# A change to a kernel

A Trainium2 kernel in raw Bass. Each change is traced through the code before it is run; then its result is given, and at the end why.

## The inputs

From the reference program:

~~~python
D_MODEL = 1024
BATCH = 1
SEQ = 1024
DEPTH = 2
N_MIX = 2
N_RWKV = (DEPTH + 1) // 2
N_ATTN = DEPTH // 2
N_VRES = max(N_RWKV - 1, 0)
RWKV_HEAD = 64
RWKV_HEADS = D_MODEL // RWKV_HEAD
DECAY_LORA = 64
ICLR_LORA = 64
VRES_LORA = 32
GATE_LORA = 128
GN_EPS = 64e-5
HEAD_DIM = 64
N_Q_HEADS = D_MODEL // HEAD_DIM
N_KV_HEADS = 4
GROUP = N_Q_HEADS // N_KV_HEADS
QKV_DIM = (N_Q_HEADS + 2 * N_KV_HEADS) * HEAD_DIM
WINDOW = 128
BLOCK = 128
ROPE_THETA = 500000.0
ROPE_DIM = HEAD_DIM // 4
D_FF = ((8 * D_MODEL // 3 + 255) // 256) * 256
RMS_EPS = 1e-6
kernel_name = "hybrid_rwkv7_swa_sink_swiglu_sandwich"
_drawn_inputs = setup_inputs
def setup_inputs(seed: int = 0) -> dict:
    key = jax.random.key(seed)
    ks = iter(jax.random.split(key, 40))
    D, H, N = D_MODEL, RWKV_HEADS, RWKV_HEAD
    nrm = lambda shape, scale: scale * jax.random.normal(next(ks), shape, jnp.float32)
    return {
        "x": nrm((BATCH, SEQ, D), 1.0),
        "norm_g": 1.0 + nrm((DEPTH, 4, D), 0.05),
        "rwkv_x_mix": jax.random.uniform(next(ks), (N_RWKV, 6, D), jnp.float32),
        "rwkv_w_rkv": nrm((N_RWKV, 3, D, D), D ** -0.5),
        "rwkv_w0": jax.random.uniform(next(ks), (N_RWKV, D), jnp.float32, -6.5, -1.5),
        "rwkv_w1": nrm((N_RWKV, D, DECAY_LORA), D ** -0.5),
        "rwkv_w2": nrm((N_RWKV, DECAY_LORA, D), 0.1 * DECAY_LORA ** -0.5),
        "rwkv_a0": nrm((N_RWKV, D), 0.1),
        "rwkv_a1": nrm((N_RWKV, D, ICLR_LORA), D ** -0.5),
        "rwkv_a2": nrm((N_RWKV, ICLR_LORA, D), 0.5 * ICLR_LORA ** -0.5),
        "rwkv_v0": 1.0 + nrm((N_VRES, D), 0.1),
        "rwkv_v1": nrm((N_VRES, D, VRES_LORA), D ** -0.5),
        "rwkv_v2": nrm((N_VRES, VRES_LORA, D), 0.5 * VRES_LORA ** -0.5),
        "rwkv_g1": nrm((N_RWKV, D, GATE_LORA), D ** -0.5),
        "rwkv_g2": nrm((N_RWKV, GATE_LORA, D), GATE_LORA ** -0.5),
        "rwkv_k_k": 0.85 + nrm((N_RWKV, D), 0.05),
        "rwkv_k_a": 1.0 + nrm((N_RWKV, D), 0.05),
        "rwkv_r_k": -0.04 + nrm((N_RWKV, H, N), 0.05),
        "rwkv_lnx_w": 1.0 + nrm((N_RWKV, D), 0.05),
        "rwkv_lnx_b": nrm((N_RWKV, D), 0.02),
        "rwkv_w_o": nrm((N_RWKV, D, D), D ** -0.5),
        "attn_w_qkv": nrm((N_ATTN, D, QKV_DIM), D ** -0.5),
        "attn_b_qkv": nrm((N_ATTN, QKV_DIM), 0.02),
        "attn_sinks": nrm((N_ATTN, N_Q_HEADS), 1.0),
        "attn_w_o": nrm((N_ATTN, N_Q_HEADS * HEAD_DIM, D), (N_Q_HEADS * HEAD_DIM) ** -0.5),
        "attn_b_o": nrm((N_ATTN, D), 0.02),
        "ffn_w_gate_up": nrm((DEPTH, D, 2 * D_FF), D ** -0.5),
        "ffn_w_down": nrm((DEPTH, D_FF, D), D_FF ** -0.5),
    }
def setup_inputs(seed=0):
    import zlib
    import numpy as np
    out = dict(_drawn_inputs(seed))
    spreads = {}
    factors = {'rwkv_w1': 8.0, 'rwkv_w2': 8.0, 'attn_sinks': 6.84}
    for name, (base, spread) in spreads.items():
        noise = np.random.default_rng([zlib.crc32(name.encode()), seed]).standard_normal(out[name].shape)
        drawn = base * np.exp(spread * noise) if base else spread * noise
        out[name] = __import__('jax').numpy.asarray(drawn.astype(out[name].dtype))
    for name, factor in factors.items():
        out[name] = (out[name] * factor).astype(out[name].dtype)
    return out
~~~

## The kernel

This version passes the check below. Parts that the changes do not touch are left out, as marked.

~~~python
from contextlib import ExitStack
import numpy as np
import concourse.bass as bass
from concourse import mybir
F32 = mybir.dt.float32
F32R = mybir.dt.float32r
ALU = mybir.AluOpType
ACT = mybir.ActivationFunctionType
AX_X = mybir.AxisListType.X
LN_EXP = "natural_log_exp_and_others"
P = 128
D = 1024
T = 1024
KT = D // P
HALF = 512
D_FF = 2816
FG = D_FF // (2 * P)
HD = 64
C = 64
NHP = D // P
DECAY = float(np.exp(-0.5))
RMS_EPS = 1e-6
GN_EPS = 64e-5
SCALE = HD ** -0.5
NKV = 4
NB = T // P
LN_SHIFT = 17
N_RKV, N_LORA, N_WO = 0, 24, 27
N_F0 = N_WO + 8
N_QKV = N_F0 + 6 * FG
N_AO = N_QKV + 12
N_F1 = N_AO + 8
N_ALL = N_F1 + 6 * FG
MIX_LAST = (7, 15, 23, 24, 25)
G0, MIX, W0, A0, KK, KA, RK, LNW, LNB = 0, 64, 112, 120, 128, 136, 144, 152, 160
BQKV, BO, SINK, EPS_RMS, EPS_GN, KSH = 168, 180, 188, 204, 205, 206
NPAR = 207
def shape_constants():
# ... lines 39 to 47 left out
    rst = np.tile((np.arange(HALF) % C != 0).astype(np.float32), (P, 1))
# ... lines 49 to 69 left out
def build_program(nc, xT, wt, par, lora2, cbase, crw, cat, out):
    ctx = ExitStack()
    with ctx:
        def keep(stack, name, shape, dt=F32):
            return stack.enter_context(nc.sbuf_tensor(name, shape, dt))
        def sem(name):
            return ctx.enter_context(nc.semaphore(name))
# ... lines 77 to 87 left out
        ps = ctx.enter_context(nc.psum_tensor("ps", [P, 4, T], F32))
# ... lines 89 to 115 left out
        TT = [[keep(s_b, f"TT{a}{g}", [P, 2, 2, P]) for g in range(2)] for a in range(2)]
# ... lines 117 to 123 left out
        SA = [keep(s_b, f"SA{g}", [P, P]) for g in range(2)]
        S = keep(s_b, "S", [P, P])
        SP = keep(s_b, "SP", [P, P])
# ... lines 127 to 136 left out
        msk = [ca[:, 2 * T + P + 256 * i:2 * T + P + 256 * i + 256] for i in range(2)]
        sc = keep(s_c, "sc", [P, 3, T])
        pT = keep(s_c, "pT", [P, 2, 4 * P])
        st = keep(s_c, "st", [P, 3, 6, 4])
# ... lines 141 to 143 left out
        rkv_d = nc.dram_tensor("rkv_scratch", [3, NHP, P, T], F32).ap()
        x_d = nc.dram_tensor("x_scratch", [P, KT, T], F32).ap()
# ... lines 146 to 166 left out
        e_ready = sem("E_ready")
        rhs_full, rhs_sbr, sa_full, sa_sbr, ds_full, s_ready = (sem(n) for n in (
            "rhs_full", "rhs_copied", "sa_full", "sa_copied", "chunk_done", "state_ready"))
        l_in, lg_in, r_in, k_in = sem("l2_loaded"), sem("l2g_loaded"), sem("r_loaded"), sem("k_loaded")
        v_in = [sem("v_loaded0"), sem("v_loaded1")]
        zw_f, za_f, mean_f, ss_f, var_f, g_f, bon_f = (sem(n + "_full") for n in ("zw", "za", "mean", "ss", "var", "g", "bonus"))
        zw_e, za_e, mean_e, ss_e, var_e, g_e, bon_e = (sem(n + "_read") for n in ("zw", "za", "mean", "ss", "var", "g", "bonus"))
        ksq_r, s_r, sm_r, P_r, ssm_r, rinv_r, prep_done, rk_r, sp_ready = (sem(n) for n in (
            "key_square", "decay_sum", "decay_sum_prev", "decays", "ss_clamped", "key_rnorm", "prep_done", "rk_ready", "state_decayed"))
        y_sb, yc_r, ysq_r, yrs_r, z_r, zhi_r, z_ready = (sem(n) for n in (
# ... lines 177 to 187 left out
            def __init__(self, eng, s):
                self.eng, self.s, self.n, self.r = eng, s, 0, 0
            def link(self, ins):
                self.n += 1
                ins.then_inc(self.s, 1)
                self.eng.wait_ge(self.s, self.r + self.n)
        def bank(b):
            return ps[:, b // 2, (b % 2) * HALF:(b % 2) * HALF + HALF]
        def halves():
            return [(0, HALF), (HALF, T)]
        def inv_bank(s, g):
            return (2 * s + g) % 3
        def prior(s, g):
            e = 2 * s + g
            if e >= 3:
                return (e - 3) // 2, (e - 3) % 2, 0
            e = {0: 27, 1: 25, 2: 26}[e]
            return e // 2, e % 2, 1
        def xs(kt):
            return (tmp if kt % 4 < 2 else sqb)[:, kt % 2, :]
        def wait_x(eng, n):
            eng.wait_ge(x_odd if n % 2 else x_ready, n // 2 + 1)
# ... lines 210 to 228 left out
        def _(pool):
# ... lines 230 to 233 left out
            def lo_part(b, kt):
                pool.wait_ge(xhi_ready, b + kt + 1)
                pool.tensor_tensor(xl[:, kt, :], xs(kt), xh[:, kt, :].bitcast(F32), ALU.subtract).then_inc(x_odd, 1)
            def lo_odd(b):
                for kt in range(1, KT, 2):
                    lo_part(b, kt)
# ... lines 240 to 246 left out
                def spill(i, u):
                    pool.wait_ge(o_full[u], i + 4 * j + 1)
                    pool.dma_start(rkv_d[j][2 * i + u], ost[:, u, :]).then_inc(o_dma[u], 16)
# ... lines 250 to 262 left out
            def load_piece(hp, pc, first):
                r = 2 * hp + pc
                if not first:
                    pool.wait_ge(prep_done, r)
                if pc == 0:
                    if not first:
                        pool.wait_ge(za_f, r)
                    pool.dma_start(l2[:], lora2[hp][:, 0:2, :]).then_inc(l_in, 16)
                if not first:
                    pool.wait_ge(bon_e, r)
                if not (first or (pc == 1 and type(hp) is int and hp == 0)):
                    pool.wait_ge(st_full[2], 8 * hp + 4 * pc - 4)
                cols = slice(pc * HALF, pc * HALF + HALF)
# ... lines 276 to 278 left out
            def load_g(hp, first):
                if not first:
                    pool.wait_ge(g_f, 2 * hp)
                pool.dma_start(l2g[:], lora2[hp][:, 2, :]).then_inc(lg_in, 16)
            def merge_masks(k, a, nopr):
                for g in range(2):
                    pool.wait_ge(st_evac[1], 2 * k + g + 1)
                    if not nopr:
                        pool.wait_ge(st_full[12], 2 * k + g - 1)
                    for lv in range(3):
                        ins = pool.tensor_tensor(Et[g][:, lv], Sm[a][g][:, :, 0, :],
                                                 me[lv].unsqueeze(1).to_broadcast([P, 2, P]), ALU.mult)
                    ins.then_inc(e_ready, 1)
            def body(hp, first, last):
                load_piece(hp, 1, False)
                merge_masks(4 * hp + 1, 1, False)
                load_g(hp, first)
                merge_masks(4 * hp + 2, 0, False)
                if not last:
                    load_piece(hp + 1, 0, False)
                merge_masks(4 * hp + 3, 1, False)
                if not last:
                    merge_masks(4 * hp + 4, 0, False)
            load_piece(0, 0, True)
# ... lines 303 to 308 left out
            pool.wait_ge(z_ready, 16)
            pool.wait_ge(ds_full, 16 * NHP)
            pool.wait_ge(e_ready, 2 * 32)
            pool.dma_start(x[:], xT).then_inc(x_in, 16)
            def residual_odd(i):
                for kt in range(1, KT, 2):
                    pool.wait_ge(scaled, KT * i + kt)
                    pool.tensor_tensor(x[:, kt, :], x[:, kt, :], y[:, kt, :], ALU.add).then_inc(res_odd, 1)
            def ffn_zero(i):
                pool.wait_ge(res_done, KT // 2 * (i + 1))
                pool.wait_ge(res_odd, KT // 2 * (i + 1))
                pool.memset(y[:], 0.0).then_inc(y_zero, 1)
# ... lines 321 to 334 left out
            for it in range(NB * NKV):
                pool.wait_ge(den_r, it + 1)
                for i in range(4):
                    p_i = sc[:, it % 3, i * 2 * P:(i + 1) * 2 * P]
                    ins = pool.tensor_scalar(p_i, p_i, st[:, it % 3, 5, i:i + 1], None, ALU.mult)
                ins.then_inc(p_n, 1)
# ... lines 341 to 348 left out
        def _(pe):
            pe.wait_ge(c_in, 32)
            def dense(n, r, slot, free, xb, count_x=False):
                pe.wait_ge(w_split, n + r + 1)
                if free is not None:
                    pe.wait_ge(mm_evac, free + r)
                for kt in range(KT):
                    if xb is not None:
                        wait_x(pe, xb + kt)
                    for j, (a, b) in enumerate(((wh, xh), (wh, xl), (wl, xh))):
# ... lines 359 to 365 left out
            def stats_y(i):
                pe.wait_ge(acc_done, (KT - 1) * (i + 1))
                for lo, hi in halves():
                    ins = pe.matmul(ps[:, 3, lo:hi], ones, rstd[:, lo:hi], start=True, stop=True)
                ins.then_inc(sum_full, 1)
            def stats(nn):
                for kt in range(KT):
                    pe.wait_ge(sq_ready, KT * nn + kt + 1)
                    for lo, hi in halves():
                        ins = pe.matmul(ps[:, 3, lo:hi], ones, sqb[:, kt % 2, lo:hi],
                                        start=(kt == 0), stop=(kt == KT - 1))
                    ins.then_inc(sq_used, 1)
            stats(0)
            def rkv(j, t, r):
                n = 8 * j + t
                if n >= 4:
                    pe.wait_ge(o_full[t % 2], (n - 4) // 2 + 1 + 2 * r)
                dense(n, 4 * r, t % 4, None, KT * j, True)
# ... lines 384 to 393 left out
            def mm(o, a, b, start, stop=True):
                return pe.matmul(o, a, b, start=start, stop=stop, skip_group_check=True)
            def stage(s, g, k, a, nopr):
                b = bank(inv_bank(s, g))
                ps_, pg, back = prior(s, g)
                if not (back and nopr):
                    pe.wait_ge(st_evac[ps_], 2 * (k - back) + pg + 1)
                cols = slice(a * 256 + g * P, a * 256 + g * P + P)
# ... lines 402 to 444 left out
            def scan(f, hp, u, first):
                c, ph = f // 3, f % 3
                g, p = c // 2, c % 2
                a, pc = u % 2, u // 2
                n = 16 * hp + 4 * u + c
                tp = slice(C * p, C * p + C)
                base = a * 256 + g * P
                cols = slice(base + C * p, base + C * p + C)
                sc, yb = bank(B_SC), bank(B_Y)
                sm, tk = Sm[a][g], tok[a][g]
                if ph == 0:
                    if c == 0:
                        pe.wait_ge(st_evac[13], 2 * (4 * hp + u) + 2)
                        if a == 0 and not (first and pc == 0):
                            pe.wait_ge(y_sb, 2 * hp + pc)
                    pe.wait_ge(s_ready, n + 1)
                    mm(sc[tp, 0:P], At[:, pc, cols], S[:], True)
                    for i in range(2):
                        hh = slice(HD * i, HD * i + HD)
                        ins = mm(sc[tp, hh], sm[:, i, 2, tp], tk[:, 0, hh], False)
                    ins.then_inc(rhs_full, 1)
                elif ph == 1:
                    mm(yb[:, cols], S[:], Rt[:, pc, cols], c == 0 and a == 0)
                    pe.wait_ge(rhs_sbr, n + 1)
                    for i in range(2):
                        ins = mm(sc[tp, P + HD * i:P + HD * i + HD], TT[a][g][:, 0, i, tp],
                                 rhs_sb[:, HD * i:HD * i + HD], i == 0)
                    ins.then_inc(sa_full, 1)
                else:
                    pe.wait_ge(sa_sbr, n + 1)
                    mm(sc[:, 2 * P:3 * P], tk[tp, 1, :], SA[g][tp, :], True)
                    mm(sc[:, 2 * P:3 * P], tk[tp, 2, :], tk[tp, 0, :], False).then_inc(ds_full, 1)
                    if p == 1:
                        for i in range(2):
                            hh = slice(HD * i, HD * i + HD)
                            mm(yb[hh, base:base + P], SA[g][:, hh], sm[:, i, 1, :], False)
                            ins = mm(yb[hh, base:base + P], tk[:, 0, hh], sm[:, i, 3, :], False)
                        ins.then_inc(y_tile, 1)
            def is0(v, below=1):
                return type(v) is int and v < below
            def prep(e, r, hp, pc):
                cols = slice(pc * HALF, pc * HALF + HALF)
                if e == 0:
                    if not is0(r):
                        pe.wait_ge(bon_e, r)
                    pe.wait_ge(l_in, 16 * (hp + 1))
                    mm(bank(B_AUX0), l2[:, 0, :], lor[:, 0, cols], True).then_inc(zw_f, 1)
                    if not is0(r):
                        pe.wait_ge(ss_e, r)
                    if not is0(r, 3):
                        pe.wait_ge(z_r, r - 2)
                    mm(bank(B_AUX1), l2[:, 1, :], lor[:, 1, cols], True).then_inc(za_f, 1)
                elif e == 1:
                    pe.wait_ge(za_e, r + 1)
                    pe.wait_ge(ksq_r, r + 1)
                    mm(bank(B_AUX1), blk, T6, True).then_inc(ss_f, 1)
                else:
                    pe.wait_ge(rk_r, r + 1)
                    mm(bank(B_AUX0), blk, T6, True).then_inc(bon_f, 1)
            def post(e, p, hp, pc, alone):
# ... lines 505 to 517 left out
                else:
                    pe.wait_ge(ss_e, p + 3 if alone == 0 else 16)
                    if not is0(p):
                        pe.wait_ge(z_r, p)
                    pe.wait_ge(lg_in, 16 * (hp + 1))
                    mm(bank(B_AUX1), l2g[:], lor[:, 2, cols], True).then_inc(g_f, 1)
            def rounds(inv, sc, busy):
                nonlocal pcs
                if inv:
                    k, u, nopr, need = inv
                    pcs = u // 2
                    pe.wait_ge(prep_done, need)
                    pe.wait_ge(bon_e, need)
                for s in range(14):
                    if busy and busy[0] and s == 0:
                        prep(0, *busy[0])
                    if inv:
                        stage(s, 0, k, u % 2, nopr)
                        stage(s, 1, k, u % 2, nopr)
                    if sc and s >= 2:
                        scan(s - 2, *sc)
                    if busy:
                        pp, qq, alone = busy
                        if qq and s == 2:
                            post(0, *qq, alone)
                        if pp and s == 3:
                            prep(1, *pp)
                        if qq and s == 6:
                            post(1, *qq, alone)
                        if qq and s == 8:
                            post(2, *qq, alone)
                        if pp and s == 10:
                            if qq:
                                pe.wait_ge(var_e, pp[0] - 1)
                            prep(2, *pp)
            pcs = 0
            def body(hp, first, last):
                rounds((4 * hp + 1, 1, False, 2 * hp + 1), (hp, 0, first),
                       ((2 * hp + 1, hp, 1), None if first else (2 * hp - 1, hp - 1, 1), 0))
                rounds((4 * hp + 2, 2, False, 2 * hp + 2), (hp, 1, first), None)
                rounds((4 * hp + 3, 3, False, 2 * hp + 2), (hp, 2, first),
                       (None if last else (2 * hp + 2, hp + 1, 0), (2 * hp, hp, 0), 1 if last else 0))
                rounds(None if last else (4 * hp + 4, 0, False, 2 * hp + 3), (hp, 3, first), None)
# ... lines 561 to 571 left out
            def project(n0, m0):
                for t in range(8):
                    dense(n0 + t, 0, t % 4, m0 + t - 3 if t >= 4 else None, None)
# ... lines 575 to 578 left out
            def ffn(L, n0, xb):
                s0 = n0 % 2
                def gate_up(n, ws, t):
                    pe.wait_ge(w_split, n + 1)
                    for kt in range(KT):
                        wait_x(pe, xb + kt)
                        for j, (a, b) in enumerate(((wh, xh), (wh, xl), (wl, xh))):
                            for lo, hi in halves():
                                ins = pe.matmul(ps[:, t, lo:hi], a[:, ws, kt * P:(kt + 1) * P], b[:, kt, lo:hi],
                                                start=(kt == 0 and j == 0), stop=(kt == KT - 1 and j == 2))
                    ins.then_inc(w_used, 1)
# ... lines 590 to 604 left out
                G = FG * L
# ... lines 606 to 612 left out
                def group(g, n, buf):
                    for t in range(4):
                        pe.wait_ge(dn_evac, 8 * (g - 2) + 4 + t + 1)
                        gate_up(n + t, (s0 + t) % 2, t)
                    down(g - 1, n + 4, s0, 0, 1 - buf, True)
                    down(g - 1, n + 5, 1 - s0, 1, 1 - buf, True)
# ... lines 619 to 627 left out
            def qkv(l):
                if l >= 2:
                    pe.wait_ge(mm_evac, 8 + l - 1)
                n = N_QKV + l
                dense(n, 0, l % 2, None, 7 * KT)
            def turn(l):
                sl = 2 + l % 2
                pe.wait_ge(mm_evac, 8 + l + 1)
                if l >= 2:
                    pe.wait_ge(rot_r, l - 1)
                if l < 10:
                    for lo, hi in halves():
                        ins = mm(ps[:, sl, lo:hi], perm, tmp[:, l % 2, lo:hi], True)
                else:
                    for n in range(NB):
                        ins = pe.transpose(ps[:, sl, n * P:(n + 1) * P], tmp[:, l % 2, n * P:(n + 1) * P], ident)
                ins.then_inc(rot_f, 1)
# ... lines 645 to 653 left out
            def scores(it):
                n, kv = it // NKV, it % NKV
                if it >= 2:
                    pe.wait_ge(sm_m, it - 1)
                for i in range(4):
                    hh = slice(HD * (i % 2), HD * (i % 2) + HD)
                    o = (i % 2) * HALF + (i // 2) * 2 * P
                    ins = mm(ps[:, it % 2, o:o + 2 * P], q[hh, 2 * kv + i // 2, n * P:(n + 1) * P],
                             kd[hh, kv, n * P:(n + 2) * P], i < 2)
                ins.then_inc(s_f, 1)
            def probs(it):
                pe.wait_ge(p_n, it + 1)
                if it >= 1:
                    pe.wait_ge(pt_r, it)
                for kk in range(2):
                    for i in range(4):
                        ins = pe.transpose(bank(4 + kk)[:, i * P:(i + 1) * P],
                                           sc[:, it % 3, i * 2 * P + kk * P:i * 2 * P + (kk + 1) * P], ident)
                ins.then_inc(pt_f, 1)
            def values(it):
                n, kv = it // NKV, it % NKV
                pe.wait_ge(pt_r, it + 1)
                if it >= 2:
                    pe.wait_ge(oz_r, it - 1)
                o = bank(6 + it % 2)
                for odd in range(2):
                    for kk in range(2):
                        ins = mm(o[HD * odd:HD * odd + HD, 0:2 * P], vt[:, n + kk, kv, :],
                                 pT[:, kk, odd * 2 * P:(odd + 1) * 2 * P], kk == 0)
                ins.then_inc(o_f, 1)
            IT = NB * NKV
# ... lines 685 to 700 left out
        def _(act):
            own = Own(act, act_own)
            def w_round(n, r, after):
                act.wait_ge(w_dma[n % 2], 8 * r + 16 * (n // 2 + 1))
                if after:
                    act.wait_ge(*after)
                act.activation(wh[:, n % 2, :], wst[:, n % 2, :], ACT.Copy).then_inc(w_hi, 1)
            def squares(nn, src):
                for kt in range(KT):
                    if nn == 0:
                        act.wait_ge(x_first[kt // 2], 16)
                    else:
                        act.wait_ge(res_odd if kt % 2 else res_done, KT // 2 * (nn - 1) + kt // 2 + 1)
                    if KT * nn + kt >= 2:
                        act.wait_ge(sq_used, KT * nn + kt - 1)
                    act.activation(sqb[:, kt % 2, :], src(kt), ACT.Square).then_inc(sq_ready, 1)
            def square_y(i, t, ready):
                act.wait_ge(*ready)
                if t >= 3:
                    act.wait_ge(acc_done, (KT - 1) * i + t - 2)
                act.activation(sqb[:, t % 2, :] if t else rstd[:], y[:, t, :], ACT.Square).then_inc(acc_sq, 1)
            def root(summed, after):
                act.preload_act_table_set(LN_EXP)
                act.wait_ge(*summed)
                if after:
                    act.wait_ge(*after)
                own.link(act.activation(rstd[:], ps[:, 3, :], ACT.Ln, bias=pr[:, EPS_RMS:EPS_RMS + 1], scale=1.0 / D))
                act.activation(rstd[:], rstd[:], ACT.Exp, scale=-0.5).then_inc(rs_ready, 1)
            def x_round(b, used=None):
                for kt in range(KT):
                    act.wait_ge(xn_ready, b + kt + 1)
                    if used is not None:
                        act.wait_ge(*((x_used, (KT - 1) * (used - 1) + kt + 1) if kt < KT - 1 else (w_used, used)))
                    act.activation(xh[:, kt, :], xs(kt), ACT.Copy).then_inc(xhi_ready, 1)
# ... lines 735 to 751 left out
            def evac(s, g, k, a):
                if s not in (2, 3, 4, 7, 8, 10, 12):
                    return
                b = bank(inv_bank(s, g))
                act.wait_ge(st_full[s], 2 * k + g + 1)
                if s == 2:
                    if not (type(k) is int and k < 2):
                        act.wait_ge(y_tile, 2 * k - 3 + g)
                    dst, n = tok[a][g][:].rearrange("p a b -> p (a b)"), 3 * P
# ... lines 761 to 769 left out
            def scan(f, hp, u, first):
                c, ph = f // 3, f % 3
                g, p = c // 2, c % 2
                n, k = 16 * hp + 4 * u + c, 4 * hp + u
                tp = slice(C * p, C * p + C)
                b = bank(B_SC)
                if ph == 0:
                    act.wait_ge(rhs_full, n + 1)
                    act.activation(rhs_sb[tp, :], b[tp, 0:P], ACT.Copy).then_inc(rhs_sbr, 1)
                elif ph == 1:
                    act.wait_ge(sa_full, n + 1)
                    if p == 0 and not (type(k) is int and k == 0):
                        act.wait_ge(y_tile, 2 * k + g - 1)
                    act.activation(SA[g][tp, :], b[tp, P:2 * P], ACT.Copy).then_inc(sa_sbr, 1)
            def prep(e, r, hp, pc):
                if e == 0:
                    if pc == 0:
                        act.wait_ge(pp_r, hp + 1)
                    if not (type(r) is int and r == 0):
                        act.wait_ge(prep_done, r)
                        act.wait_ge(bon_f, r)
                    act.wait_ge(zw_f, r + 1)
                    act.activation(T0, bank(B_AUX0), ACT.Sigmoid, bias=pcp[:, 0:1]).then_inc(zw_e, 1)
                    act.wait_ge(za_f, r + 1)
                    act.activation(T5, bank(B_AUX1), ACT.Sigmoid, bias=pcp[:, 1:2]).then_inc(za_e, 1)
                    act.preload_act_table_set(LN_EXP)
                    act.wait_ge(k_in, 16 * (r + 1))
                    act.activation(T6, kin[:], ACT.Square, scale=pcp[:, 2:3]).then_inc(ksq_r, 1)
                elif e == 1:
                    act.wait_ge(s_r, r + 1)
                    act.activation(T2, T1, ACT.Exp, scale=-DECAY)
                    act.activation(T3, T1, ACT.Exp, scale=DECAY)
                    act.wait_ge(sm_r, r + 1)
                    act.activation(T4, T0, ACT.Exp, scale=-DECAY).then_inc(P_r, 1)
                else:
                    act.wait_ge(ss_e, r + 1)
                    own.link(act.activation(T6, T6, ACT.Ln, scale=float(2 ** LN_SHIFT)))
                    act.activation(T6, T6, ACT.Exp, scale=-0.5, bias=pr[:, KSH:KSH + 1]).then_inc(rinv_r, 1)
            def post(e, p, hp, pc):
# ... lines 809 to 818 left out
                else:
                    act.wait_ge(z_r, p + 1)
                    act.activation(xh[:, hp, pc * HALF:(pc + 1) * HALF], zt, ACT.Copy).then_inc(zhi_r, 1)
            def rounds(inv, sc, busy):
                for s in range(14):
                    if busy:
                        pp, qq = busy
                        if qq and s == 0:
                            post(0, *qq)
                    if inv:
                        evac(s, 0, inv[0], inv[1] % 2)
                        evac(s, 1, inv[0], inv[1] % 2)
                    if sc and s >= 2:
                        scan(s - 2, *sc)
                    if busy:
                        if pp and s == 0:
                            prep(0, *pp)
                        if pp and s == 2:
                            prep(1, *pp)
                        if qq and s == 4:
                            post(1, *qq)
                        if pp and s == 5:
                            prep(2, *pp)
                        if qq and s == 7:
                            post(2, *qq)
                        if qq and s == 10:
                            post(3, *qq)
            def body(hp, first, last):
                rounds((4 * hp + 1, 1), (hp, 0, first), ((2 * hp + 1, hp, 1), None if first else (2 * hp - 1, hp - 1, 1)))
                rounds((4 * hp + 2, 2), (hp, 1, first), None)
                rounds((4 * hp + 3, 3), (hp, 2, first), (None if last else (2 * hp + 2, hp + 1, 0), (2 * hp, hp, 0)))
                rounds(None if last else (4 * hp + 4, 0), (hp, 3, first), None)
# ... lines 851 to 863 left out
            def project(i, n0, m0, used, bias):
                for t in range(8):
                    w_round(n0 + t + 1, 0, (w_used, used + t))
                    act.wait_ge(w_used, used + t + 1)
                    if bias is None:
                        ins = act.activation(y[:, t, :], ps[:, t % 4, :], ACT.Copy)
                    else:
                        ins = act.activation(y[:, t, :], ps[:, t % 4, :], ACT.Identity, bias=pr[:, bias + t:bias + t + 1])
                    ins.then_inc(mm_evac, 1)
                    square_y(i, t, (mm_evac, m0 + t + 1))
# ... lines 874 to 878 left out
            def ffn(L, n0, used):
                s0 = n0 % 2
                def silu(g, i, count):
                    act.wait_ge(w_used, count)
                    if not (type(g) is int and g == 0):
                        act.wait_ge(up_mul, 2 * g + i - 1)
                    act.activation(sqb[:, i, :], ps[:, 2 * i, :], ACT.Silu).then_inc(sg_ready, 1)
                def hidden(g, i, buf):
                    act.wait_ge(up_mul, 2 * g + i + 1)
                    act.activation(hidh[:, buf, i, :], tmp[:, i, :], ACT.Copy).then_inc(hid_hi, 1)
                G = FG * L
# ... lines 890 to 897 left out
                def group(g, n, r, u, prev, buf):
                    w_round(n + 1, r, prev)
                    silu(g, 0, u + 1)
                    w_round(n + 2, r, (w_used, u + 1))
                    w_round(n + 3, r, (w_used, u + 2))
                    hidden(g, 0, buf)
                    silu(g, 1, u + 3)
                    w_round(n + 4, r, (w_used, u + 3))
                    w_round(n + 5, r, (w_used, u + 4))
                    hidden(g, 1, buf)
                    w_round(n + 6, r, (dn_full, 8 * (g - 1) + 4))
# ... lines 909 to 926 left out
            def heads_in(l):
                w_round(N_QKV + l + 1, 0, (w_used, U0 + l) if l >= 1 else (dn_full, 8 * FG))
                act.wait_ge(w_used, U0 + l + 1)
                if l >= 2:
                    act.wait_ge(rot_r, l - 1)
                act.activation(tmp[:, l % 2, :], ps[:, l % 2, :], ACT.Identity,
                               bias=pr[:, BQKV + l:BQKV + l + 1]).then_inc(mm_evac, 1)
            def v_out(l):
                act.wait_ge(rot_f, l + 1)
                kv = 2 * (l - 10)
                act.activation(vt[:, 1:NB + 1, kv:kv + 2, :].rearrange("p n a b -> p n (a b)"),
                               ps[:, 2 + l % 2, :].rearrange("p (n c) -> p n c", c=P), ACT.Copy).then_inc(rot_r, 1)
# ... lines 939 to 948 left out
            def soft(it):
                act.wait_ge(nm_r, it + 1)
                b = it % 3
                act.activation(st[:, b, 3, :], st[:, b, 3, :], ACT.Exp)
                for i in range(4):
                    ins = act.activation(sc[:, b, i * 2 * P:(i + 1) * 2 * P], sc[:, b, i * 2 * P:(i + 1) * 2 * P], ACT.Exp,
                                         bias=st[:, b, 1, i:i + 1], accum_out=st[:, b, 2, i:i + 1])
                ins.then_inc(p_r, 1)
            def turned(it):
                act.wait_ge(pt_f, it + 1)
                if it >= 1:
                    act.wait_ge(o_f, it)
                act.activation(pT[:].rearrange("p a b -> p (a b)"), ps[:, 2, :], ACT.Copy).then_inc(pt_r, 1)
            def o_hi(it):
                n, kv = it // NKV, it % NKV
                act.wait_ge(o_f, it + 1)
                act.activation(xh[:, 2 * kv:2 * kv + 2, n * P:(n + 1) * P],
                               bank(6 + it % 2)[:, 0:2 * P].rearrange("p (a b) -> p a b", b=P), ACT.Copy).then_inc(o_r, 1)
            IT = NB * NKV
# ... lines 968 to 986 left out
        def _(dve):
            own = Own(dve, dve_own)
            stt = dve.scalar_tensor_tensor
            def w_lo(n, ws):
                dve.wait_ge(w_hi, n + 1)
                dve.tensor_tensor(wl[:, ws, :], wst[:, ws, :], wh[:, ws, :].bitcast(F32), ALU.subtract).then_inc(w_split, 1)
            def x_split(b, make):
                def lo(kt):
                    dve.wait_ge(xhi_ready, b + kt + 1)
                    dve.tensor_tensor(xl[:, kt, :], xs(kt), xh[:, kt, :].bitcast(F32), ALU.subtract).then_inc(x_ready, 1)
                for kt in range(KT):
                    if b + kt >= 4:
                        wait_x(dve, b + kt - 4)
                    make(kt).then_inc(xn_ready, 1)
                    if kt >= 2 and kt % 2 == 0:
                        lo(kt - 2)
                lo(KT - 2)
            def g_col(c, kt):
                return pr[:, c + kt:c + kt + 1]
            def normed(gc):
                def make(kt):
                    return stt(out=xs(kt), in0=x[:, kt, :], scalar=g_col(gc, kt), in1=rstd[:], op0=ALU.mult, op1=ALU.mult)
                return make
            def add_square(i, t):
                dve.wait_ge(acc_sq, KT * i + t + 1)
                if t > 1:
                    dve.wait_ge(acc_done, (KT - 1) * i + t - 1)
                dve.tensor_tensor(rstd[:], rstd[:], sqb[:, t % 2, :], ALU.add).then_inc(acc_done, 1)
            def residual(i, gc, ready):
                dve.wait_ge(rs_ready, 2 * i + 2)
                if ready:
                    dve.wait_ge(*ready)
                for j in range(KT // 2):
                    for kt in (2 * j + 1, 2 * j):
                        stt(out=y[:, kt, :], in0=y[:, kt, :], scalar=g_col(gc, kt), in1=rstd[:], op0=ALU.mult, op1=ALU.mult).then_inc(scaled, 1)
                    dve.wait_ge(scaled, KT * i + 2 * j + 2)
                    dve.tensor_tensor(x[:, 2 * j, :], x[:, 2 * j, :], y[:, 2 * j, :], ALU.add).then_inc(res_done, 1)
            w_lo(0, 0)
            dve.wait_ge(rs_ready, 1)
            dve.wait_ge(pool_own, 1)
            def first_norm(kt):
                stt(out=h[:, kt, 1:T + 1], in0=h[:, kt, 1:T + 1], scalar=g_col(G0, kt), in1=rstd[:],
                    op0=ALU.mult, op1=ALU.mult).then_inc(h_ready, 1)
                if kt % 2 == 0:
                    dve.wait_ge(h_ready, kt + 1)
                    dve.tensor_tensor(xx[:, kt, :], h[:, kt, 0:T], h[:, kt, 1:T + 1], ALU.subtract).then_inc(xx_ready, 1)
            def mixed(j):
                def make(kt):
                    if j == 0 and kt + 2 < KT:
                        first_norm(kt + 2)
                    if j == 0:
                        dve.wait_ge(xx_odd if kt % 2 else xx_ready, kt // 2 + 1)
                        dve.wait_ge(h_ready, kt + 1)
                    return stt(out=xs(kt), in0=xx[:, kt, :], scalar=g_col(MIX + KT * j, kt), in1=h[:, kt, 1:T + 1],
                               op0=ALU.mult, op1=ALU.add)
                return make
            first_norm(0)
            first_norm(1)
            x_split(0, mixed(0))
            for n in range(N_LORA + 3):
                w_lo(n + 1, (n + 1) % 2)
                if n in MIX_LAST:
                    j = MIX_LAST.index(n) + 1
                    x_split(KT * j, mixed(j))
            def evac(s, g, k, a):
                b = bank(inv_bank(s, g))
                tt0 = TT[a][g][:, 0].rearrange("p a b -> p (a b)")
                if s < 2:
                    dve.wait_ge(st_full[s], 2 * k + g + 1)
                    if s == 0 and not (type(k) is int and k < 2):
                        dve.wait_ge(y_tile, 2 * k - 3 + g)
                    dve.tensor_tensor(Sm[a][g][:, s].rearrange("p (i j) c -> p i (j c)", i=2),
                                      b.rearrange("p (i c) -> p i c", i=2),
                                      m_si.unsqueeze(1).to_broadcast([P, 2, 2 * P]), ALU.mult).then_inc(st_evac[s], 1)
                    if s == 1:
                        dve.wait_ge(st_evac[0], 2 * k + g + 1)
                        dve.wait_ge(st_evac[1], 2 * k + g + 1)
                        dve.tensor_tensor(Dt[g][:], Sm[a][g][:, :, 0, :], mu8.unsqueeze(1).to_broadcast([P, 2, P]),
                                          ALU.mult).then_inc(dt_ready, 1)
                        dve.wait_ge(dt_ready, 2 * k + g + 1)
                        dve.tensor_tensor(TT[a][g][:, 0], Dt[g][:], ident.unsqueeze(1).to_broadcast([P, 2, P]),
                                          ALU.add).then_inc(x1_ready, 1)
                elif s == 5:
                    dve.wait_ge(st_full[5], 2 * k + g + 1)
                    dve.tensor_tensor(tt0, tt0, b[:, 0:2 * P], ALU.add)
                    dve.tensor_copy(Dn[g][:].rearrange("p a b -> p (a b)"), b[:, 2 * P:4 * P]).then_inc(st_evac[5], 1)
                elif s in (6, 13):
                    dve.wait_ge(st_full[s], 2 * k + g + 1)
                    dve.tensor_tensor(tt0, tt0, b[:, 0:2 * P], ALU.add).then_inc(st_evac[s], 1)
                elif s in (9, 11):
                    dve.wait_ge(st_full[s], 2 * k + g + 1)
                    tt = TT[a][g][:].rearrange("p a b c -> p (a b c)")
                    dve.tensor_tensor(tt, tt, b, ALU.add).then_inc(st_evac[s], 1)
            def scan(f, hp, u, first):
                c, ph = f // 3, f % 3
                a, pc = u % 2, u // 2
                n = 16 * hp + 4 * u + c
                pe_col = pend[:, pc, 4 * a + c:4 * a + c + 1]
                if ph == 0:
                    if u == 0 and c == 0:
                        if not first:
                            dve.wait_ge(ds_full, 16 * hp)
                            dve.memset(S[:], 0.0).then_inc(s_ready, 1)
                        else:
                            dve.memset(rhs_sb[:], 0.0)
                            dve.memset(S[:], 0.0).then_inc(s_ready, 1)
                    dve.wait_ge(s_ready, n + 1)
                    dve.tensor_scalar(SP[:], S[:], pe_col, None, ALU.mult).then_inc(sp_ready, 1)
                elif ph == 2 and not (u == 3 and c == 3):
                    dve.wait_ge(ds_full, n + 1)
                    dve.wait_ge(sp_ready, n + 1)
                    b = bank(B_SC)
                    for i in range(2):
                        hh = slice(HD * i, HD * i + HD)
                        ins = stt(out=S[hh, hh], in0=b[hh, 2 * P + HD * i:2 * P + HD * i + HD], scalar=pe_col[hh, :], in1=SP[hh, hh],
                                  op0=ALU.mult, op1=ALU.add)
                    ins.then_inc(s_ready, 1)
            def prep(e, r, hp, pc, after):
                if e == 0:
                    if pc == 0:
                        src = pr[:, W0:W0 + 40].rearrange("p (v h) -> p v h", h=NHP)[:, :, hp:hp + 1] if type(hp) is int else \
                            pr[:, W0:W0 + 40].rearrange("p (v h) -> p v h", h=NHP)[:, :, bass.ds(hp, 1)]
                        own.link(dve.tensor_copy(pcp[:, 0:5].unsqueeze(2), src))
                        dve.tensor_scalar(pcp[:, 5:6], pcp[:, 3:4], -1.0, 1.0, ALU.mult, ALU.add).then_inc(pp_r, 1)
                elif e == 1:
                    dve.wait_ge(zw_e, r + 1)
                    dve.tensor_tensor_scan(T1, rst, T0, 0.0, ALU.mult, ALU.add).then_inc(s_r, 1)
                    dve.wait_ge(s_r, r + 1)
                    dve.tensor_tensor(T0, T1, T0, ALU.subtract).then_inc(sm_r, 1)
                elif e == 2:
                    dve.wait_ge(ss_f, r + 1)
                    dve.tensor_scalar(T6, bank(B_AUX1), 1e-24, None, ALU.max).then_inc(ss_e, 1)
                elif e == 3:
                    dve.wait_ge(P_r, r + 1)
                    dve.wait_ge(rinv_r, r + 1)
                    dve.wait_ge(r_in, 16 * (r + 1))
                    dve.wait_ge(za_e, r + 1)
                    if after is not None:
                        dve.wait_ge(y_tile, after)
                    own.link(stt(out=T7, in0=kin[:], scalar=pcp[:, 2:3], in1=T6, op0=ALU.mult, op1=ALU.mult))
                    stt(out=At[:, pc, :], in0=T7, scalar=-1.0, in1=T4, op0=ALU.mult, op1=ALU.mult)
                    own.link(dve.tensor_tensor(T7, T7, T5, ALU.mult))
                    dve.tensor_tensor(Bt[:, pc, :], T7, T3, ALU.mult)
                elif e == 4:
                    own.link(dve.tensor_scalar(T5, T5, pcp[:, 3:4], pcp[:, 5:6], ALU.mult, ALU.add))
                    own.link(dve.tensor_tensor(T5, T5, kin[:], ALU.mult))
                elif e == 5:
                    dve.tensor_tensor(Kt[:, pc, :], T5, T3, ALU.mult)
                    dve.tensor_tensor(Rt[:, pc, :], rin[:], T2, ALU.mult)
                    stt(out=T6, in0=rin[:], scalar=pcp[:, 4:5], in1=T5, op0=ALU.mult, op1=ALU.mult).then_inc(rk_r, 1)
                    dve.tensor_copy(pend[:, pc, :], T2.rearrange("p (n c) -> p n c", c=C)[:, :, C - 1]).then_inc(prep_done, 1)
                else:
                    dve.wait_ge(bon_f, r + 1)
                    dve.wait_ge(v_in[pc], 16 * (hp + 1))
                    dve.tensor_tensor(bon[:, pc, :], bank(B_AUX0), vin[:, pc, :], ALU.mult).then_inc(bon_e, 1)
            def post(e, p, hp, pc):
                if e == 0:
                    if pc == 0:
                        src = pr[:, LNW:LNW + 16].rearrange("p (v h) -> p v h", h=NHP)
                        src = src[:, :, hp:hp + 1] if type(hp) is int else src[:, :, bass.ds(hp, 1)]
                        dve.tensor_copy(pcq[:].unsqueeze(2), src).then_inc(pq_r, 1)
                    dve.wait_ge(mean_f, p + 1)
                    stt(out=ysb[:], in0=bank(B_AUX0), scalar=-1.0 / HD, in1=ysb[:], op0=ALU.mult, op1=ALU.add).then_inc(yc_r, 1)
                elif e == 1:
                    dve.wait_ge(var_e, p + 1)
                    dve.wait_ge(g_f, p + 1)
                    dve.wait_ge(pq_r, hp + 1)
                    own.link(stt(out=zt, in0=ysb[:], scalar=pcq[:, 0:1], in1=psq, op0=ALU.mult, op1=ALU.mult))
                    own.link(stt(out=zt, in0=zt, scalar=pcq[:, 1:2], in1=bon[:, pc, :], op0=ALU.add, op1=ALU.add))
                    dve.tensor_tensor(zt, zt, bank(B_AUX1), ALU.mult).then_inc(z_r, 1)
                else:
                    dve.wait_ge(zhi_r, p + 1)
                    cols = slice(pc * HALF, pc * HALF + HALF)
                    dve.tensor_tensor(xl[:, hp, cols], zt, xh[:, hp, cols].bitcast(F32), ALU.subtract).then_inc(z_ready, 1)
            def rounds(inv, sc, busy):
                for s in range(14):
                    if busy and busy[0] and s == 0:
                        prep(0, *busy[0])
                    if inv:
                        evac(s, 0, inv[0], inv[1] % 2)
                        evac(s, 1, inv[0], inv[1] % 2)
                    if sc and s >= 2:
                        scan(s - 2, *sc)
                    if busy:
                        pp, qq = busy
                        if pp and s == 1:
                            prep(1, *pp)
                        if qq and s == 2:
                            post(0, *qq)
                        if pp and s == 4:
                            prep(2, *pp)
                        if pp and 6 <= s <= 8:
                            prep(s - 3, *pp)
                        if qq and s == 9:
                            post(1, *qq)
                        if pp and s == 11:
                            prep(6, *pp)
                        if qq and s == 12:
                            post(2, *qq)
            own.n = own.r = 0
            dve.wait_ge(a_in, 16)
            dve.wait_ge(lo_ready, 3)
            for e in range(7):
                prep(e, 0, 0, 0, None)
            rounds((0, 0), None, None)
            def body(hp, first, last):
                rounds((4 * hp + 1, 1), (hp, 0, first),
                       ((2 * hp + 1, hp, 1, None if first else 8 * hp), None if first else (2 * hp - 1, hp - 1, 1)))
                rounds((4 * hp + 2, 2), (hp, 1, first), None)
                rounds((4 * hp + 3, 3), (hp, 2, first),
                       (None if last else (2 * hp + 2, hp + 1, 0, 8 * hp + 4), (2 * hp, hp, 0)))
                rounds(None if last else (4 * hp + 4, 0), (hp, 3, first), None)
            body(0, True, False)
            n = own.n
            per = 13
            with dve.Fori(1, NHP - 1) as hp:
                own.r = per * hp - per
                body(hp, False, False)
            assert own.n == n + per, own.n - n
            own.n, own.r = n + per * (NHP - 2), 0
            body(NHP - 1, False, True)
            for e in range(3):
                post(e, 15, NHP - 1, 1)
            for t in range(8):
                w_lo(N_WO + t + 1, (N_WO + t + 1) % 2)
                if t >= 1:
                    add_square(0, t)
            residual(0, G0 + KT, (x_in, 16))
            dve.wait_ge(rs_ready, 3)
            x_split(6 * KT, normed(G0 + 2 * KT))
            def ffn(L, n0):
                s0 = n0 % 2
                G = FG * L
                def hidden(g, i):
                    dve.wait_ge(sg_ready, 2 * g + i + 1)
                    dve.wait_ge(w_used, used(g, i))
                    dve.tensor_tensor(tmp[:, i, :], sqb[:, i, :], ps[:, 2 * i + 1, :], ALU.mult).then_inc(up_mul, 1)
                def hidden_lo(g, i, buf):
                    dve.wait_ge(hid_hi, 2 * g + i + 1)
                    dve.tensor_tensor(hidl[:, buf, i, :], tmp[:, i, :], hidh[:, buf, i, :].bitcast(F32),
                                      ALU.subtract).then_inc(hid_ready, 1)
                def used(g, i):
                    return (N_F0 if L == 0 else N_F0 + 4 * FG + 20) + 4 * (g - G) + 2 * i + 2
                def add(g, m):
                    dve.wait_ge(dn_full, 8 * g + m + 1)
                    dve.tensor_tensor(y[:, m, :], y[:, m, :], ps[:, m % 4, :], ALU.add).then_inc(dn_evac, 1)
                for t in (1, 2, 3):
                    w_lo(n0 + t, (s0 + t) % 2)
                hidden(G, 0)
                hidden_lo(G, 0, 0)
                w_lo(n0 + 4, s0)
                hidden(G, 1)
                hidden_lo(G, 1, 0)
                dve.wait_ge(y_zero, L + 1)
                def group(g, n, buf):
                    for t in (1, 2, 3):
                        w_lo(n + t, (s0 + t) % 2)
                    hidden(g, 0)
                    hidden_lo(g, 0, buf)
                    w_lo(n + 4, s0)
                    w_lo(n + 5, 1 - s0)
                    hidden(g, 1)
                    hidden_lo(g, 1, buf)
                    for m in range(4):
                        add(g - 1, m)
                    w_lo(n + 6, s0)
# ... lines 1253 to 1290 left out
            def masked(it):
# ... lines 1292 to 1294 left out
                if it >= 3:
                    dve.wait_ge(pt_f, it - 2)
                s3 = sc[:, b, :].rearrange("p (i c) -> p i c", c=2 * P)
                dve.tensor_tensor(s3, ps[:, it % 2, :].rearrange("p (i c) -> p i c", c=2 * P),
                                  msk[min(n, 1)].unsqueeze(1).to_broadcast([P, 4, 2 * P]), ALU.add).then_inc(sm_m, 1)
# ... lines 1300 to 1305 left out
            def denominators(it):
                b = it % 3
                dve.wait_ge(p_r, it + 1)
                own.link(dve.tensor_tensor(st[:, b, 4, :], st[:, b, 2, :], st[:, b, 3, :], ALU.add))
                dve.reciprocal(st[:, b, 5, :], st[:, b, 4, :]).then_inc(den_r, 1)
            def o_lo(it):
                n, kv = it // NKV, it % NKV
                dve.wait_ge(o_r, it + 1)
                dst = slice(n * P, (n + 1) * P)
                dve.tensor_tensor(xl[:, 2 * kv:2 * kv + 2, dst], bank(6 + it % 2)[:, 0:2 * P].rearrange("p (a b) -> p a b", b=P),
                                  xh[:, 2 * kv:2 * kv + 2, dst].bitcast(F32), ALU.subtract).then_inc(oz_r, 1)
            IT = NB * NKV
# ... lines 1318 to 1339 left out
    def tiles(w):
        k, n = w.shape
        return w.reshape(k // P, P, n // P, P).transpose(2, 1, 0, 3).reshape(n // P, P, -1)
    def wide(w):
        return np.concatenate([w, np.zeros((w.shape[0], P - w.shape[1]), w.dtype)], 1)
    def ffn(L):
        gu, dn = tiles(f["ffn_w_gate_up"][L]), f["ffn_w_down"][L]
        dn = dn.reshape(FG, 2, P, 2, HALF).transpose(0, 3, 2, 1, 4).reshape(FG, 2, P, T)
        seq = []
        for g in range(FG + 1):
            if g < FG:
                for t in (2 * g, 2 * g + 1):
                    seq += [gu[t], gu[D_FF // P + t]]
            if g >= 1:
                seq += [dn[g - 1, 0], dn[g - 1, 1]]
        return np.stack(seq)
# ... lines 1356 to 1359 left out
    def cols(v):
        return v.reshape(-1, P).T
# ... lines 1362 to 1369 left out
    def tall(w):
        w = np.concatenate([w, np.zeros((P - w.shape[0], D), w.dtype)], 0)
        return w.reshape(P, NHP, P).transpose(1, 0, 2)
# ... lines 1373 to 1376 left out
def kernel(**inputs):
    import concourse.bacc as bacc
    from concourse.bass_utils import run_bass_kernel_spmd
    nc = bacc.Bacc("TRN2", target_bir_lowering=False, num_devices=1)
    names = ("xT", "wt", "par", "lora2", "cbase", "crw", "cat")
    arrays = dict(zip(names, lay_out(inputs)))
    aps = [nc.dram_tensor(n, arrays[n].shape, F32, kind="ExternalInput").ap() for n in names]
    out = nc.dram_tensor("out", [P, KT, T], F32, kind="ExternalOutput").ap()
    build_program(nc, *aps, out)
    r = run_bass_kernel_spmd(nc, [arrays], core_ids=[0])
    got = r.results[0]["out"]
    return np.ascontiguousarray(got.transpose(1, 0, 2).reshape(1, D, T).transpose(0, 2, 1))
~~~

## The check

Each version is built for the chip and then run in the instruction-level simulator with its race detector on. The run must end, and the outputs must be finite and agree with the reference within bounds. A version can fail by a data race, a semaphore race, a deadlock, NaN or inf, wrong values, a read of memory that it has not written, or a refusal by the build. The simulator fills memory that was never written with NaN and refuses most reads of bytes that still belong to an earlier tile.

## Change 1, to the kernel above

~~~diff
--- before.py
+++ after.py
@@ -1077,19 +1077,19 @@
                     dve.wait_ge(st_full[s], 2 * k + g + 1)
                     tt = TT[a][g][:].rearrange("p a b c -> p (a b c)")
                     dve.tensor_tensor(tt, tt, b, ALU.add).then_inc(st_evac[s], 1)
+            def reset(hp, first):
+                if first:
+                    dve.memset(rhs_sb[:], 0.0)
+                else:
+                    dve.wait_ge(ds_full, 16 * hp)
+                    dve.wait_ge(sp_ready, 16 * hp)
+                dve.memset(S[:], 0.0).then_inc(s_ready, 1)
             def scan(f, hp, u, first):
                 c, ph = f // 3, f % 3
                 a, pc = u % 2, u // 2
                 n = 16 * hp + 4 * u + c
                 pe_col = pend[:, pc, 4 * a + c:4 * a + c + 1]
                 if ph == 0:
-                    if u == 0 and c == 0:
-                        if not first:
-                            dve.wait_ge(ds_full, 16 * hp)
-                            dve.memset(S[:], 0.0).then_inc(s_ready, 1)
-                        else:
-                            dve.memset(rhs_sb[:], 0.0)
-                            dve.memset(S[:], 0.0).then_inc(s_ready, 1)
                     dve.wait_ge(s_ready, n + 1)
                     dve.tensor_scalar(SP[:], S[:], pe_col, None, ALU.mult).then_inc(sp_ready, 1)
                 elif ph == 2 and not (u == 3 and c == 3):
@@ -1159,6 +1159,8 @@
                     cols = slice(pc * HALF, pc * HALF + HALF)
                     dve.tensor_tensor(xl[:, hp, cols], zt, xh[:, hp, cols].bitcast(F32), ALU.subtract).then_inc(z_ready, 1)
             def rounds(inv, sc, busy):
+                if sc and sc[1] == 0:
+                    reset(sc[0], sc[2])
                 for s in range(14):
                     if busy and busy[0] and s == 0:
                         prep(0, *busy[0])
~~~

### Trace

1. Inventory.
 - Hunk 1 adds `reset(hp, first)` on the vector engine. It memsets `rhs_sb` when first, otherwise waits `ds_full >= 16*hp` and `sp_ready >= 16*hp`, and then memsets `S` with a `s_ready` increment. It also removes the same memsets, and the `ds_full` wait, from `scan` phase 0.
 - Hunk 2 calls `reset(sc[0], sc[2])` at the head of `rounds` when `sc[1] == 0`, ahead of slot s = 0. No shape, PSUM bank or DMA changes.

2. Call count. The scan tuple is `(hp, u, first)`, so `sc[1]` is the Python integer u and `sc[0]` is hp. `rounds((0, 0), None, None)` has no scan and skips the call. Each `body` has four rounds with u = 0, 1, 2, 3, so `reset` runs once per hp: with `first` True in `body(0, True, False)`, False in the loop for hp 1 to 6, and False for 7. The old condition `u == 0 and c == 0` under `ph == 0` also fired once per hp. The memset now comes before slot 0 instead of in slot 2.

3. Does `s_ready` keep its count? Per hp, the reset gives 1. Phase 2 gives 1 for every chunk except u = 3, c = 3, so 15. The total is 16. For hp = 0, the first wait `n + 1 = 1` is met by the memset. For hp = 3, the reset brings 48 to 49, and the first scan wait is 49. For hp = 7, it brings 112 to 113. All increments come from the vector queue in one order, so each threshold names one increment.

4. Can `sp_ready >= 16*hp` be met? Phase 0 occurs at f = 0, 3, 6, 9, four times per round and sixteen per hp, each with `.then_inc(sp_ready, 1)`. At hp = 1 the wait is 16, whose last increment belongs to u = 3, c = 3 and was issued in slot 11 of the preceding round. At hp = 7 it is 112. Every producer precedes the wait on the same queue, so the engine does not wait for anything behind itself. This wait also holds the memset until the last read of `S` by `dve.tensor_scalar(SP[:], S[:], ...)` has completed.

5. Does the earlier `ds_full` wait deadlock? At hp = 1 the vector engine stops at `ds_full >= 16` before its slot 0 of round k = 5. Increment 16 is the tensor engine's scan f = 11 in slot 13 of the round with inv k = 4 and scan u = 3. Ahead of it on that queue is `stage(13, ...)`. By `prior`, e = 26 and 27 need entries 23 and 24, meaning evacuations (11, 1) and (12, 0), both from that same round. The vector engine's `evac(13)` there waits for `st_full[13]`, which comes before scan f = 11.
 - Scan f = 11 itself waits `sa_sbr`, written by the scalar engine's f = 10 in slot 12 of the same round, after `sa_full`.
 - Scan f = 9 needs `s_ready` 16, which is the vector phase 2 of c = 2 in slot 10.
 - That round has `busy` None on all three engines, so no `prep` or `post` is interleaved.
 Nothing needed for increment 16 lies in the vector engine's round k = 5. Pool's part, `merge_masks(4 * hp + 4, ...)`, comes after `load_piece(hp + 1, 0)`. That piece waits on `prep_done`, `bon_e`, `za_f` and `st_full[2]`: counts reached in earlier rounds of the body or, for `st_full[2]`, by an already issued stage. The cycle does not form.

6. The last iteration and the loop form. `body(7)` waits 112 on both semaphores, the counts left by hp = 0 to 6. Inside the loop, `16*hp` is the expression form that the removed `ds_full` wait used on this engine. `own.link` is not called in `reset`, so the assertion of 13 links still counts the same calls.

7. Is `S` still being read by the tensor engine at the memset? The readers are `mm(sc[tp, 0:P], At[...], S[:])` in phase 0 and `mm(yb[:, cols], S[:], ...)` in phase 1. Both precede the phase 2 matmul carrying `ds_full` on that queue. The Trainium skill's TensorE page states that matmuls start and complete in program order, so `ds_full` at 16*hp covers both readers. This closes for every hp above 0.

8. Last write of `S` before the memset: phase 2 of u = 3, c = 2 increments `s_ready`. The phase 0 of c = 3 waited on it before its read, so that write is complete.

9. First trip. `rhs_sb` and `S` are cleared at the head of the round with scan (0, 0). Could another engine touch `rhs_sb` then? Its writer on the scalar engine waits `rhs_full >= 1`, and that matmul waits `s_ready >= 1`, carried by the later of the two vector memsets. Its matmul readers come after `rhs_sbr`. The chain is the same as before the move. If these buffers occupy space of phase A tensors, the preceding `rounds((0, 0), None, None)` ended with `st_full[13]`, so the tensor engine is already past its projections. The allocation lines for `rhs_sb` are left out and nothing is inferred from them.

10. Did a consumer rely on `s_ready` coming after slot 0 and 1 work? Formerly, `s_ready` at 16*hp+1 also implied that `prep(1)` and the evacuations of slots 0 and 1 had been issued first. The tensor scan f = 0 of u = 0 reads `At[:, 0, cols]`, `Sm[0][g]` and `tok[0][g]`, while the evacuations of k = 4*hp+1 write `Sm[1]`, `Dt` and `TT[1]`. `At` is gated by `prep_done`, and `Sm`/`TT` by `st_evac[13]` in `if c == 0`. Stages have their own `st_evac` waits. No read loses its guard.

11. PSUM side. Can an earlier f = 0 matmul into `bank(B_SC)` meet a vector or scalar read? The last vector read was c = 2's delta, covered by `s_ready` 16*hp. Chunk 15 has no vector read, since `not (u == 3 and c == 3)`. The scalar read of `b[tp, P:2 * P]` ended at `sa_sbr`, which the tensor engine awaited. The y bank keeps its `y_sb` wait. Neither bank has a new overlap.

12. The opposite direction: `SP` is rewritten by phase 0 of the new hp. Its last reader is the `stt` of u = 3, c = 2, whose `s_ready` increment was awaited before the previous `SP` write. The RAW on `S` after the memset is held by `dve.wait_ge(s_ready, n + 1)` in `scan`.

13. Operands: both memsets are float32 SBUF writes on the vector engine, unchanged in shape. Legality is unaffected.

14. Weighing. The riskiest new access is the early memset of `S` at hp >= 1, against the tensor engine's last phase 1 read. `dve.wait_ge(ds_full, 16 * hp)` closes it, and `sp_ready` closes the vector engine's own read. The cost is a vector stall at the head of each body with hp >= 1, with no cycle behind it. The forecast is that the version passes.

Verdict before the run: it passes the check (chance of passing: 95 in 100).

### Result

The version passed the check.

## Why change 1 passed

A near version failed with a data race:

~~~text
RaceCondition: Single-core race (core 0)
WRITE(S) without proper synchronization with prior op READ(S) which is DVE instruction #310, but this WRITE is only synchronized with DVE instructions through #309.
Prior Instruction I-13544 : DVE TensorScalarPtr wait:S[state_ready]>=16 out=[dt.float32@SP_set:[[128, 128], [1, 128]]] in=[dt.float32@S_set:[[128, 128], [1, 128]], dt.float32@pend_set+15:[[16, 128], [1, 1]]] op0=AluOpType.mult reverse0=False op1=AluOpType.bypass reverse1=False apply_transpose=False is_tensor_scalar_addr=False is_scalar_tensor_tensor=False is_tensor_tensor_scan=False negate_second_output=False  update:S[state_decayed]++1
[cut]
~~~

From that version to this one:

~~~diff
--- before.py
+++ after.py
@@ -1083,4 +1083,5 @@
                 else:
                     dve.wait_ge(ds_full, 16 * hp)
+                    dve.wait_ge(sp_ready, 16 * hp)
                 dve.memset(S[:], 0.0).then_inc(s_ready, 1)
             def scan(f, hp, u, first):
~~~

The sensitive place is the vector engine's last read of `S` before each reset: chunk u = 3, c = 3, `dve.tensor_scalar(SP[:], S[:], ...)` in slot 11. No later `s_ready` increment follows it, because phase 2 is skipped for that chunk. `ds_full` reports tensor-engine matmuls, which do not wait for this read.

In the starting kernel the memset sat in slot 2, behind `dve.wait_ge(st_evac[0], 2 * k + g + 1)`, `dve.wait_ge(st_evac[1], ...)` and `dve.wait_ge(dt_ready, ...)` in `evac` at slot 1. These are waits on later instructions of the same queue, so they covered the read. Moving the memset to the head of `rounds` loses that cover.

The near version shows it. Its message names the read that waited `state_ready` >= 16, the hp = 0, chunk 15 read, as DVE #310, and says the write of `S` is synchronized only through #309. By the printed order, the instruction just before that read is the slot 11 evacuation (11, 1), which comes after the `stt` whose increment made `s_ready` 16. `stage(13, ...)` on the tensor engine waits for that evacuation, and the `ds_full` increment follows it, so the vector engine's waits reach back to #309 but not to #310. The one line that differs, `dve.wait_ge(sp_ready, 16 * hp)`, waits on the increment of #310 itself; at hp = 1 it asks 16.

The deciding rule comes from the message: queue order alone does not count as synchronization between a read and a later write on the vector engine. The wait supplies it.

On a chip. No chip run of this version is shown, and a pass in the simulator leaves that open.

The trace in hindsight. Step 4 decided it: the `sp_ready` wait "also holds the memset until the last read of `S`" has completed, and the near version's message confirms that this read needs it. Step 7 closes the tensor engine's reads through `ds_full`. The trace does not say what guarded the read before the move, among others the self-waits in `evac` at slot 1; step 10 lists other effects of leaving slots 0 and 1 but not this one. The result settles the deadlock question of step 5 and the buffer-reuse doubt of step 9 for the simulator; step 9 touched the left-out allocation of `rhs_sb`.

To carry over. When a write is moved earlier on the same engine queue, list the waits it used to stand behind and check that each earlier read of that buffer, above all one with no later consumer, is still covered by a wait or an explicit drain.
